# A change to a kernel

A Trainium2 kernel in Tile. Each change is traced through the code before it is run; then its result is given, and at the end why.

## The inputs

From the reference program:

~~~python
D_MODEL = 1024
BATCH = 1
SEQ = 1024
DEPTH = 2
N_MIXERS = 2
Q_BLOCK = 128
EPS = 1e-6
POS_OFFSET_MAX = 4096
MLA_HEADS = 16
MLA_NOPE = 64
MLA_ROPE = 32
MLA_V = 64
MLA_Q_RANK = 384
MLA_KV_RANK = 256
ROPE_BASE = 10000.0
MLA_GATE = MLA_HEADS * MLA_V
MLA_IN = MLA_Q_RANK + MLA_KV_RANK + MLA_ROPE + MLA_GATE
DIFF_HD = 64
DIFF_HEADS = D_MODEL // (2 * DIFF_HD)
DIFF_W = DIFF_HEADS * 2 * DIFF_HD
DIFF_IN = 4 * DIFF_W
N_MLA = (DEPTH + 1) // 2
N_DIFF = DEPTH // 2
kernel_name = "hybrid_mla_diffattn_adaln_encoder"
_drawn_inputs = setup_inputs
def setup_inputs(seed: int = 0) -> dict:
    key = jax.random.key(seed)
    ks = jax.random.split(key, 24)
    f32 = jnp.float32
    D = D_MODEL
    def nrm(k, shape, fan_in):
        return jax.random.normal(k, shape, f32) * (fan_in ** -0.5)
    def gain(k, shape):
        return 1.0 + 0.02 * jax.random.normal(k, shape, f32)
    x = jax.random.normal(ks[0], (BATCH, SEQ, D), f32)
    c = jax.random.normal(ks[1], (BATCH, D), f32)
    offs = jax.random.randint(ks[2], (BATCH, 1), 0, POS_OFFSET_MAX, dtype=jnp.int32)
    positions = (offs + jnp.arange(SEQ, dtype=jnp.int32)[None, :]).astype(jnp.int32)
    return {
        "x": x,
        "c": c,
        "positions": positions,
        "ada_w": nrm(ks[3], (DEPTH, D, 3 * D), D),
        "ada_b": 0.02 * jax.random.normal(ks[4], (DEPTH, 3 * D), f32),
        "norm_g": gain(ks[5], (DEPTH, D)),
        "mla_w_in": nrm(ks[6], (N_MLA, D, MLA_IN), D),
        "mla_q_norm_g": gain(ks[7], (N_MLA, MLA_Q_RANK)),
        "mla_w_q_up": nrm(ks[8], (N_MLA, MLA_Q_RANK, MLA_HEADS * (MLA_NOPE + MLA_ROPE)), MLA_Q_RANK),
        "mla_kv_norm_g": gain(ks[9], (N_MLA, MLA_KV_RANK)),
        "mla_w_kv_up": nrm(ks[10], (N_MLA, MLA_KV_RANK, MLA_HEADS * (MLA_NOPE + MLA_V)), MLA_KV_RANK),
        "mla_w_o": nrm(ks[11], (N_MLA, MLA_GATE, D), MLA_GATE),
        "diff_w_in": nrm(ks[12], (N_DIFF, D, DIFF_IN), D),
        "diff_lq1": 0.1 * jax.random.normal(ks[13], (N_DIFF, DIFF_HD), f32),
        "diff_lk1": 0.1 * jax.random.normal(ks[14], (N_DIFF, DIFF_HD), f32),
        "diff_lq2": 0.1 * jax.random.normal(ks[15], (N_DIFF, DIFF_HD), f32),
        "diff_lk2": 0.1 * jax.random.normal(ks[16], (N_DIFF, DIFF_HD), f32),
        "diff_head_g": gain(ks[17], (N_DIFF, 2 * DIFF_HD)),
        "diff_w_o": nrm(ks[18], (N_DIFF, DIFF_W, D), DIFF_W),
        "final_g": gain(ks[19], (D,)),
    }
def setup_inputs(seed=0):
    import zlib
    import numpy as np
    out = dict(_drawn_inputs(seed))
    spreads = {}
    factors = {'ada_b': 2.768,
     'norm_g': 5.533,
     'mla_q_norm_g': 8.0,
     'mla_kv_norm_g': 8.0,
     'diff_lq1': 3.784,
     'diff_lk1': 5.814,
     'diff_lq2': 3.726,
     'diff_lk2': 5.218,
     'diff_head_g': 8.0,
     'final_g': 2.822}
    for name, (base, spread) in spreads.items():
        noise = np.random.default_rng([zlib.crc32(name.encode()), seed]).standard_normal(out[name].shape)
        drawn = base * np.exp(spread * noise) if base else spread * noise
        out[name] = __import__('jax').numpy.asarray(drawn.astype(out[name].dtype))
    for name, factor in factors.items():
        out[name] = (out[name] * factor).astype(out[name].dtype)
    return out
~~~

## The kernel

This version passes the check below. Parts that the changes do not touch are left out, as marked.

~~~python
import math
from contextlib import ExitStack
import concourse.bass as bass
import concourse.tile as tile
from concourse import mybir
from concourse.masks import make_identity
F32 = mybir.dt.float32
F32R = mybir.dt.float32r
I32 = mybir.dt.int32
AF = mybir.ActivationFunctionType
ALU = mybir.AluOpType
AX = mybir.AxisListType
PSUM = bass.MemoryType.PSUM
DRAM = bass.MemoryType.DRAM
P = 128
# ... lines 16 to 46 left out
def body(tc, x, c, positions, ada_w, ada_b, norm_g, mla_w_in, mla_q_norm_g, mla_w_q_up,
         mla_kv_norm_g, mla_w_kv_up, mla_w_o, diff_w_in, diff_lq1, diff_lk1, diff_lq2,
# ... lines 49 to 51 left out
    with ctx:
# ... lines 53 to 55 left out
        psp = ctx.enter_context(tc.tile_pool(name="ps", bufs=2, space=PSUM))
# ... lines 57 to 64 left out
        def S_():
            return psp.tile([P, 2, 512], F32, tag="S", name=nm("S"))
        def T_():
            return psp.tile([P, 512], F32, tag="T", name=nm("T"))
        def A_():
            return psp.tile([P, 512], F32, tag="A", name=nm("A"))
# ... lines 71 to 74 left out
        V, A, G, T = nc.vector, nc.scalar, nc.gpsimd, nc.tensor
        f = lambda ap: ap.bitcast(F32)
        def hi(eng, o, i):
            if eng == "A":
                A.activation(o, i, AF.Copy)
            elif eng == "V":
                V.tensor_copy(o, i)
            else:
                G.tensor_scalar(o, i, 1.0, 1.0, op0=ALU.mult, op1=ALU.mult)
        def lo(eng, o, i, h):
            (V if eng == "V" else G).tensor_tensor(o, i, f(h), op=ALU.subtract)
        def rsqrt_steps(v, y, t):
            V.tensor_scalar(y.bitcast(I32), v.bitcast(I32), 1, None, op0=ALU.logical_shift_right)
            yield 1
            V.tensor_scalar(y.bitcast(I32), y.bitcast(I32), -1.0, 1597463007.0, op0=ALU.mult, op1=ALU.add)
            yield 1
            for _ in range(3):
# ... lines 92 to 95 left out
                V.scalar_tensor_tensor(y, t, 1.5, y, op0=ALU.add, op1=ALU.mult)
# ... lines 97 to 102 left out
        def mm3(ps, pairs, lh, ll, rh, rl):
            n = len(pairs)
            for i, k in enumerate(pairs):
# ... lines 106 to 108 left out
        class Rows:
# ... lines 110 to 112 left out
            def alloc(self, hf, js=range(4)):
                for j in js:
                    for z in range(2):
                        self.t[z, hf, j] = page((P, 2, 512), F32R, self.name)
            def half(self, z, k, hf):
                return self.t[z, hf, k // 2][:, k % 2, :]
            def tile(self, z, k, st):
                return self.half(z, k, st // 4)[:, (st % 4) * P:(st % 4 + 1) * P]
# ... lines 121 to 143 left out
        def small_columns():
            A.activation(ce, crow, AF.Tanh, scale=0.5)
            V.tensor_scalar(ce, ce, 0.5, 0.5, op0=ALU.mult, op1=ALU.add)
            V.tensor_tensor(ce, ce, crow, op=ALU.mult)
            tp = T_()
            T.transpose(tp[:, 0:8], ce, ident[0:8, 0:8])
            V.tensor_copy(cT, tp[:, 0:8])
            tp = T_()
# ... lines 152 to 158 left out
            tp = T_()
# ... lines 160 to 162 left out
        def norm_rows(src, e):
            norm_scale(src, row_sums(src), e)
# ... lines 165 to 169 left out
        def norm_scale(src, ss, e):
            ms = cl(4, "ms")
            V.tensor_scalar(ms, ss, 1.0 / D, EPS, op0=ALU.mult, op1=ALU.add)
            r = rsqrt(ms, 4)
            for j in range(4):
                (V if e[j % len(e)] == "V" else G).tensor_scalar(src[j], src[j], r[:, j:j + 1], 1.0, op0=ALU.mult, op1=ALU.mult)
        def transpose4(xn, kt, ps=T_):
            tp = ps()
            for j in range(4):
                T.transpose(tp[:, j * P:(j + 1) * P], xn[j][:, kt * P:(kt + 1) * P], ident)
            return tp
        def ada_acc(layer, part):
            def load(k):
                w = page(name="adaw")
                nc.sync.dma_start(w, ada_w[layer, k * P:(k + 1) * P, part * D:(part + 1) * D])
                return w
            ws = []
            for k in range(8 + AHEAD):
# ... lines 188 to 193 left out
                elif k > 0:
                    V.scalar_tensor_tensor(acc, ws[k], cT[:, k:k + 1], acc, op0=ALU.mult, op1=ALU.add)
                yield acc if k >= 0 else 1
        def ada_red(acc, red, part):
            for j in range(2):
                tp = T_()
                for i in range(4):
                    T.transpose(tp[:, i * P:(i + 1) * P], acc[:, (4 * j + i) * P:(4 * j + i + 1) * P], ident)
                V.tensor_reduce(red[:, part, 4 * j:4 * j + 4], tp.rearrange("p (a b) -> p a b", b=P),
                                axis=AX.X, op=ALU.add)
        def ada_cols(layer, accs):
            for part in range(2):
                for acc in ada_acc(layer, part):
                    yield
                accs.append(acc)
        def ada_cols_end(layer, accs, res):
            red = cst([P, 2, 8], f"ada{layer}")
            for part in range(2):
                ada_red(accs[part], red, part)
                yield
            b, a = red[:, 0, :], red[:, 1, :]
            V.tensor_tensor(red.rearrange("p a b -> p (a b)"), red.rearrange("p a b -> p (a b)"), ab[layer], op=ALU.add)
            V.scalar_tensor_tensor(a, a, 1.0, ng[layer], op0=ALU.add, op1=ALU.mult)
            res += [a, b]
        def ada_gate(layer):
            for acc in ada_acc(layer, 2):
                yield
            g = page(name="gate")
            nc.sync.dma_start(g[0:1, :], ada_b[layer:layer + 1, 2 * D:3 * D])
            yield
            V.tensor_tensor(acc[0:1, :], acc[0:1, :], g[0:1, :], op=ALU.add)
            yield
            for j in range(2):
                tp = A_()
# ... lines 228 to 243 left out
        def wsplit(raws, kn):
            tiles = []
            for raw in raws:
                shape = (P, kn, D // kn)
                h_, l_ = page(shape, F32R, "wh"), page(shape, F32R, "wl")
                hi("V", h_, raw)
# ... lines 250 to 252 left out
        def silu_of(ps, o, n):
            e = page(name="sig")[:, 0:n]
            A.activation(e, ps, AF.Tanh, scale=0.5)
            V.tensor_scalar(e, e, 0.5, 0.5, op0=ALU.mult, op1=ALU.add)
            V.tensor_tensor(o, ps, e, op=ALU.mult)
        def wo_load(w, k):
            raw = page(name="woraw")
            nc.sync.dma_start(raw, w[k * P:(k + 1) * P, :])
            return raw
        def wo_split(raw, e):
            h_, l_ = page(dt=F32R, name="woh"), page(dt=F32R, name="wol")
            hi(e, h_, raw)
            lo("P", l_, raw, h_)
            return h_, l_
        def o_split(oT, og, hf, k):
            src = og[k][:, hf * 512:(hf + 1) * 512]
            hi("A", oT.half(0, k, hf), src)
            lo("V", oT.half(1, k, hf), src, oT.half(0, k, hf))
        def out_k(ps, st, oT, wo, k, ns=(0, 1)):
            for n in ns:
                cn = slice(n * 512, (n + 1) * 512)
                o = ps[n] if isinstance(ps, tuple) else ps[:, n]
                T.matmul(o, oT.tile(0, k, st), wo[k][0][:, cn], start=k == 0, stop=False)
                T.matmul(o, oT.tile(0, k, st), wo[k][1][:, cn], start=False, stop=False)
                T.matmul(o, oT.tile(1, k, st), wo[k][0][:, cn], start=False, stop=k == 7)
        def out_mm(ps, st, oT, wo, ks):
            for n in range(2):
                for k in ks:
                    out_k(ps, st, oT, wo, k, (n,))
        def project_out(st, oT, wo, gate, res, o, ps=None):
            if ps is None:
                ps = S_()
                out_mm(ps, st, oT, wo, range(8))
            if isinstance(ps, tuple):
                for n in range(2):
                    sl = slice(n * 512, (n + 1) * 512)
                    V.tensor_tensor(o[:, sl], ps[n], gate[:, sl], op=ALU.mult)
            else:
                V.tensor_tensor(o, ps.rearrange("p a b -> p (a b)"), gate, op=ALU.mult)
            G.tensor_tensor(o, o, res, op=ALU.add)
        def pump(g, n=1):
            for _ in range(n):
                if next(g, 0) == 0:
                    return
        NL = LAT // 2
# ... lines 298 to 305 left out
        hT = Rows("hT")
        acc3 = []
        half = lambda ps, n: (ps[n][:, 0:NL] if isinstance(ps, tuple) else ps[:, n, 0:NL])
        def lat_mm(ps, st, ks):
            for n in range(2):
                for k in ks:
                    o = half(ps, n)
                    T.matmul(o, hT.tile(0, k, st), wlat(k, n, 0), start=k == 0, stop=False)
                    T.matmul(o, hT.tile(0, k, st), wlat(k, n, 1), start=False, stop=False)
                    T.matmul(o, hT.tile(1, k, st), wlat(k, n, 0), start=False, stop=k == 7)
        def ada_load(c):
            ws = []
            for kk in range(2):
                for part in (0, 1):
                    w = page((P, 4, 256), name="adaw")
                    nc.sync.dma_start(w, ada_w[0, kk * 512:(kk + 1) * 512, part * D + c * 256:part * D + (c + 1) * 256]
# ... lines 322 to 324 left out
        def wlat_load(c, ws):
            for kt in (2 * c, 2 * c + 1):
                w = page((P, 2, NL), name="wlat")
                nc.sync.dma_start(w.rearrange("p a b -> p (a b)"), mla_w_in[0, kt * P:(kt + 1) * P, 0:LAT])
                ws.append(w)
            return ws
        def ada_sums(c, ws):
            acc = accs[c] = page((P, 2, 256), name="acc")
            for k in range(8):
                for part in (0, 1):
                    w, a = ws[2 * (k // 4) + part][:, k % 4], acc[:, part]
                    if k == 0:
                        V.tensor_scalar(a, w, cT[:, 0:1], None, op0=ALU.mult)
                    else:
                        V.scalar_tensor_tensor(a, w, cT[:, k:k + 1], a, op0=ALU.mult, op1=ALU.add)
                yield 1
        def lat_weights(c, ws):
            for kt in (2 * c, 2 * c + 1):
                w = ws[4 + kt - 2 * c]
                for n in range(2):
                    hi("A", wlat(kt, n, 0), w[:, n])
                    lo("P", wlat(kt, n, 1), w[:, n], wlat(kt, n, 0))
        def ada_turn(c):
            tp = T_()
# ... lines 349 to 351 left out
        def ada_columns(c, tp):
            cs = slice(2 * c, 2 * c + 2)
            V.tensor_reduce(ab0[:, :, cs], tp.rearrange("p (q a b) -> p q a b", q=2, b=P), axis=AX.X, op=ALU.add)
            V.tensor_tensor(ab0[:, :, cs], ab0[:, :, cs], ab[0].rearrange("p (a b) -> p a b", b=8)[:, :, cs], op=ALU.add)
            V.scalar_tensor_tensor(ab0[:, 1, cs], ab0[:, 1, cs], 1.0, ng[0][:, cs], op0=ALU.add, op1=ALU.mult)
        def h0_tiles(c):
            for hf in range(2):
                hT.alloc(hf, (c,))
                for kt in (2 * c, 2 * c + 1):
                    sl = slice(hf * 512, (hf + 1) * 512)
                    t = page((P, 512), name="ht")
                    a, b = ab0[:, 1, kt:kt + 1], ab0[:, 0, kt:kt + 1]
                    A.activation(hT.half(0, kt, hf), xnT[kt][:, sl], AF.Identity, scale=a, bias=b)
                    A.activation(t, xnT[kt][:, sl], AF.Identity, scale=a, bias=b)
                    yield lambda kt=kt, hf=hf, t=t: lo("P" if kt % 2 or hf else "V", hT.half(1, kt, hf), t, hT.half(0, kt, hf))
# ... lines 367 to 372 left out
        with tc.manual_schedule(engines=MAN):
# ... lines 374 to 381 left out
            norm_scale(xt[0:4], ss[0], "VP")
            for hf in range(2):
                for kt in range(8):
                    o, tp = xnT[kt][:, hf * 512:(hf + 1) * 512], transpose4(xt[4 * hf:4 * hf + 4], kt, A_ if kt & 2 else T_)
                    if kt % 2 and hf == 0:
# ... lines 387 to 389 left out
                    if hf == 0 and kt == 3:
                        norm_scale(xt[4:8], ss[1], "VP")
# ... lines 392 to 394 left out
            acc3 += [S_(), S_(), (A_(), A_())]
            for c_ in range(4):
# ... lines 397 to 399 left out
                pump(sums, 1)
                ada_columns(c_, tp)
                lat_weights(c_, ws[c_])
                for fn in h0_tiles(c_):
                    pump(sums, 2)
                    fn()
                pump(sums, 9)
# ... lines 407 to 412 left out
        for i, v in enumerate(INV_FREQ):
# ... lines 414 to 417 left out
        for i, off in enumerate((0.25, 0.0)):
            kk, r = tr[:, 3], tr[:, 1 + i]
            V.tensor_scalar(kk, ang, 0.5 / math.pi, off, op0=ALU.mult, op1=ALU.add)
            V.tensor_scalar(kk, kk, ROUND, None, op0=ALU.add)
            V.tensor_scalar(kk, kk, ROUND, None, op0=ALU.subtract)
            src = ang
            for p in two_pi_parts():
                V.scalar_tensor_tensor(r, kk, -p, src, op0=ALU.mult, op1=ALU.add)
                src = r
            if off:
                V.tensor_scalar(r, r, 0.5 * math.pi, None, op0=ALU.add)
# ... lines 429 to 433 left out
        def latents(st):
# ... lines 435 to 440 left out
            else:
                ps = S_()
                lat_mm(ps, st, range(8))
            t = page((P, LAT), name="lat")
            if isinstance(ps, tuple):
                for n in range(2):
                    V.tensor_copy(t[:, n * NL:(n + 1) * NL], half(ps, n))
# ... lines 448 to 460 left out
            G.tensor_tensor(krs[:, j, 16:32], tmp[:, 32:48], tmp[:, 48:64], op=ALU.add)
        def lat_norm(hf):
            lat, sq, sk, krs = lats[hf]
            ms = cl(8, "msl")
            V.tensor_scalar(ms[:, 0:4], sq, 1.0 / QR, EPS, op0=ALU.mult, op1=ALU.add)
            V.tensor_scalar(ms[:, 4:8], sk, 1.0 / KVR, EPS, op0=ALU.mult, op1=ALU.add)
# ... lines 467 to 471 left out
            for i in range(5):
                tp = transpose4(lat, i, A_ if i % 2 else T_)
# ... lines 474 to 477 left out
                A.activation(latH[i][:, sl], tp, AF.Copy, scale=g)
                V.scalar_tensor_tensor(latL[i][:, sl], tp, g, f(latH[i][:, sl]), op0=ALU.mult, op1=ALU.subtract)
            tp = T_()
# ... lines 481 to 485 left out
            hi("A", Kh[0][NOPE:QK0, sl], tp[0:ROPE, :])
            V.tensor_tensor(Kl[0][NOPE:QK0, sl], tp[0:ROPE, :], f(Kh[0][NOPE:QK0, sl]), op=ALU.subtract)
        og = {}
        OGD = drp.tile([8, P, D], F32, name="OGD")
        def gate_load(m):
            og[m] = page(name="og")
            nc.sync.dma_start(og[m], OGD[m])
        def gate_tile(w):
# ... lines 494 to 496 left out
            ps = S_()
            for hf in range(2):
                mm3(ps[:, hf], range(8), lambda k: wh(k, al), lambda k: wlo(k, al),
                    lambda k: hT.half(0, k, hf), lambda k: hT.half(1, k, hf))
# ... lines 501 to 510 left out
        def trig_T(reps):
            res = []
            for rep in reps:
                dst = page(name="trigT")
                for hf in range(2):
                    tp = A_() if hf else T_()
# ... lines 517 to 519 left out
                res.append(dst)
            return res
# ... lines 522 to 531 left out
        def rope_split(raws):
            rwh, rwl = page((P, 3, 2, 8, 16), F32R, "rwh"), page((P, 3, 2, 8, 16), F32R, "rwl")
            for pr, raw in enumerate(raws):
                for X in range(2):
                    s_ = raw[:, :, :, NOPE + X * 16:NOPE + X * 16 + 16]
                    d_ = slice(2 * pr, 2 * pr + 2)
                    hi("P", rwh[:, :, X, d_, :], s_)
# ... lines 539 to 541 left out
        def rope_half(g, w, hf):
            sl = slice(hf * 512, (hf + 1) * 512)
            px = []
            for X in range(2):
                ps = A_()
# ... lines 547 to 556 left out
            G.tensor_tensor(m[:, 1], m[:, 1], m2[:, 1], op=ALU.add)
            hi("A", rh, m)
# ... lines 559 to 571 left out
        def v_split(raw):
            w = page((P, 2, 2, 256), F32R, "vw")
            for k in range(2):
                o = lambda z: w[:, z, k].rearrange("p (a b) -> p a b", b=64)
                hi("P", o(0), raw[:, k, :, 64:128])
                lo("P", o(1), raw[:, k, :, 64:128], o(0))
            return w
        def v_rows(qd, s2, psum=A_):
# ... lines 580 to 590 left out
            for i in range(4):
                t = Vt[4 * qd + i]
                hi("A", t[:, 2 * s2:2 * s2 + 2, 0:64], pv[:, :, i])
# ... lines 594 to 607 left out
        def qk_split(raw, kraw):
            qw = page((P, 2, 3, 2, 64), F32R, "qw")
            hi("P", qw[:, 0], raw[:, :, :, 0:64])
            lo("P", qw[:, 1], raw[:, :, :, 0:64], qw[:, 0])
            kw = page((P, 2, 2, 2, 64), F32R, "kw")
            hi("P", kw[:, 0], kraw[:, :, :, 0:64])
            lo("P", kw[:, 1], kraw[:, :, :, 0:64], kw[:, 0])
            return (lambda z, k: qw[:, z, k].rearrange("p a b -> p (a b)")), (lambda z, k: kw[:, z, k].rearrange("p a b -> p (a b)"))
        def q_half(pr, qw, hf, psum=A_):
# ... lines 617 to 619 left out
            for i in range(2):
# ... lines 621 to 625 left out
                A.activation(q[0:64, 0], src, AF.Copy, scale=SC0)
# ... lines 627 to 629 left out
        def k_half(pr, kw, hf, psum=A_):
# ... lines 631 to 633 left out
            for i in range(2):
                b = (2 * pr + i) % 3
                src = ps[i * 64:(i + 1) * 64, :]
                hi("A", Kh[b][0:64, sl], src)
# ... lines 638 to 641 left out
        def transpose_unit(p, pth, ptl, j, n):
            tp = T_()
            for i in range(4):
                kt = 4 * n + i
                T.transpose(tp[:, i * P:(i + 1) * P], p[:, kt * P:(kt + 1) * P], ident)
            return tp
        def split_unit(tp, pth, ptl, j, n):
            src = tp.rearrange("p (a b) -> p a b", b=P)
            o = slice(j * P, (j + 1) * P)
            hi("A", pth[n][:, :, o], src)
            V.tensor_tensor(ptl[n][:, :, o], src, f(pth[n][:, :, o]), op=ALU.subtract)
        class Unit0:
            def __init__(self, u):
                self.h, self.qt = divmod(u, 8)
            def scores(self):
# ... lines 657 to 659 left out
                self.ps = S_()
# ... lines 661 to 668 left out
            def softmax(self):
                l = cl(1, "l", 4)
                p = self.p = page(name="p")
                A.activation(p.rearrange("p (a b) -> p a b", b=512), self.ps, AF.Exp, bias=self.m, accum_out=l)
# ... lines 673 to 686 left out
        def pv0(h, ch):
            v = Vt[h]
            ps = A_()[:, 0:256]
            for z, t in enumerate((ch.h, ch.l)):
                for kt in range(8):
                    T.matmul(ps, v[:, kt, :], t[kt // 4][:, kt % 4, :], start=z + kt == 0, stop=z == 1 and kt == 7)
            return ps
        def out0(h, qc, ps):
# ... lines 695 to 699 left out
            V.tensor_tensor(t[r, :], ps[r, :], t[r, :], op=ALU.add)
            G.tensor_tensor(og[h // 2][r, sl], t[r, :], og[h // 2][r, sl], op=ALU.mult)
        fill = {}
        def at(step, fn):
            fill.setdefault(step, []).append(fn)
        W0 = {}
        for pr in range(1, H0 // 2):
            b = 16 * (pr - 1)
            at(b + 12, lambda pr=pr: gate_load(pr))
            at(b + 3, lambda pr=pr: W0.update({pr: qk_load(pr)}))
            at(b + 5, lambda pr=pr: W0.update({pr: qk_split(*W0[pr])}))
            for i, (which, hf) in enumerate((("k", 0), ("k", 1), ("q", 0), ("q", 1))):
                if which == "k":
                    at(b + 7 + 2 * i, lambda pr=pr, hf=hf: k_half(pr, W0[pr][1], hf))
                else:
                    at(b + 7 + 2 * i, lambda pr=pr, hf=hf: q_half(pr, W0[pr][0], hf))
        for qd in range(1, H0 // 4):
            b = 32 * qd - 16
            at(b - 3, lambda qd=qd: Vw.update({qd: v_load(qd)}))
            at(b - 1, lambda qd=qd: Vw.update({qd: v_split(Vw[qd])}))
            for i, s in enumerate((1, 3, 5, 15)):
                at(b + s, lambda qd=qd, i=i: v_rows(qd, i))
# ... lines 722 to 736 left out
        def dist_tile(qt, kph, kpl):
            d = page(name="dist")
            V.tensor_scalar(d, kph, posT[:, 8 + qt:9 + qt], 65536.0, op0=ALU.subtract, op1=ALU.mult)
            V.scalar_tensor_tensor(d, kpl, posT[:, 16 + qt:17 + qt], d, op0=ALU.subtract, op1=ALU.add)
            return d
        def lambda_load():
            lp = page((1, 8, 64), name="lrow")
            for i, ap in enumerate((diff_lq1, diff_lk1, diff_lq2, diff_lk2)):
                nc.sync.dma_start(lp[:, i, :], ap[0:1, :])
            return lp
        def lambda_row(lp):
            lsum, ltmp = cst([1, 2], "lsum"), lp[:, 4:6]
            for i in range(2):
                V.tensor_tensor(ltmp[:, i], lp[:, 2 * i], lp[:, 2 * i + 1], op=ALU.mult)
            V.tensor_reduce(lsum, ltmp, axis=AX.X, op=ALU.add)
            yield
            A.activation(lsum, lsum, AF.Exp)
            yield
            nlam1 = cst([1, 1], "nlam1")
            V.tensor_tensor(nlam1, lsum[:, 1:2], lsum[:, 0:1], op=ALU.subtract)
            V.tensor_scalar(nlam1, nlam1, -LINIT, None, op0=ALU.add)
            yield nlam1
        for st in range(5):
            latents(st)
        w = wsplit(*raws[0])
        raws.append(gload(1))
        reps = trig_rep()
        latents(5)
        lat_norm(0)
        latents(6)
        latents(7)
        accs1 = []
        def ada_all():
            yield from ada_cols(1, accs1)
            yield from ada_gate(0)
        ada = ada_all()
        rw, qraws, stores = None, None, []
        for m in range(8):
            if m == 6:
                qw, kw = qk_split(*qkw)
                Vw[0] = v_split(vw)
            raws.append(gload(m + 2))
            if m in (0, 3):
                qraws = rope_load(m // 3)
            pump(ada, 2)
            for fn in stores:
                fn()
            stores = []
            wn = wsplit(*raws[m + 1]) if m + 1 < 8 else None
            o = gate_tile(w)
            stores.append(lambda m=m, o=o: nc.sync.dma_start(OGD[m], o))
            pump(ada, 3)
            w = wn
            if m == 1:
                lat_norm(1)
                cosT, sinT = trig_T(reps)
            if m in (1, 4):
                rw = rope_split(qraws)
            elif m in (2, 3, 5, 6):
                g, hf = divmod(m - 2 - (m > 4), 2)
                stores.append(lambda t=rope_half(g, rw, hf): rope_store(*t))
            if m == 4:
                vw, qkw = v_load(0), qk_load(0)
            if m == 6:
                for i in (1, 2):
                    Kh.append(page((QK0, D), F32R, "Kh"))
                    Kl.append(page((QK0, D), F32R, "Kl"))
                    nc.sync.dma_start(f(Kh[i][NOPE:QK0, :]), f(Kh[0][NOPE:QK0, :]))
                    nc.sync.dma_start(f(Kl[i][NOPE:QK0, :]), f(Kl[0][NOPE:QK0, :]))
                for hf in range(2):
                    k_half(0, kw, hf, T_)
                for hf in range(2):
                    q_half(0, qw, hf)
        for fn in stores:
            fn()
        gate_load(0)
        for i in range(4):
            v_rows(0, i, T_ if i % 2 else A_)
        NU = 8 * H0
        units = [Unit0(u) for u in range(NU)]
        chunks = [Chunk() for _ in range(NU // 2)]
        wo, wor, oT = [], [], Rows("oT")
        once = {}
        gg = ada_gate(1)
        for i in range(16):
            at(34 + 2 * i, lambda: pump(gg))
        at(NU - 2, lambda: once.update(gate=row_load(GD[0])))
        at(24, lambda: once.update(lp=lambda_row(lambda_load())))
        for i in range(3):
            at(27 + 2 * i, lambda: once.update(lam=next(once["lp"])))
        at(58, lambda: once.update(rows=key_rows_load()))
        at(60, lambda: once.update(keys=key_rows(*once["rows"])))
        for i in range(8):
            at(62 + 4 * i, lambda i=i: once.update(d=dist_tile(i, *once["keys"])))
            at(63 + 4 * i, lambda: A.activation(once["d"], once["d"], AF.Abs))
            at(64 + 4 * i, lambda i=i: nc.sync.dma_start(DD[i], once["d"]))
        ada1 = ada_cols_end(1, accs1, ab1)
# ... lines 834 to 844 stand in the diff
                if u + 2 < NU:
# ... lines 846 to 858 stand in the diff
                    units[u + 2].maximum()
                if 0 <= u < NU:
                    chunks[u // 2].split(units[u], tps)
                if done:
                    out0(ch // 4, ch % 4, ps)
                for fn in fill.get(u, ()):
                    fn()
        A1, B1 = ab1
        X1 = drp.tile([D, D], F32, name="X1")
        OD = drp.tile([H1, P, D], F32, name="OD")
        hT = Rows("hT")
        def res_tile(src, st):
            t = page(name="res")
            nc.sync.dma_start(t, src[st * P:(st + 1) * P, :])
# ... lines 873 to 890 stand in the diff
                self.h = h
                self.kk, self.v, self.qq = None, None, [None] * 2
        heads = [Head(h) for h in range(H1)]
        COLS = {"Q": 0, "K": D, "V": 2 * D, "G": 3 * D}
        def block_load(kind, h):
            raw = page((P, 8, P), name="wblk")
            c0 = COLS[kind] + h * P
            nc.sync.dma_start(raw, diff_w_in[0, :, c0:c0 + P].rearrange("(j p) n -> p j n", p=P))
            return raw
        def block_split(raw):
            h_, l_ = page((P, 8, P), F32R, "wbh"), page((P, 8, P), F32R, "wbl")
            hi("V", h_, raw)
            lo("P", l_, raw, h_)
            return h_, l_
        def block_mm(ps, w, hf, ks):
            for k in ks:
                a, b = hT.half(0, k, hf), hT.half(1, k, hf)
                T.matmul(ps, w[0][:, k], a, start=k == 0, stop=False)
                T.matmul(ps, w[0][:, k], b, start=False, stop=False)
                T.matmul(ps, w[1][:, k], a, start=False, stop=k == 7)
        def k_done(hd, hf, ps):
            if hf == 0:
                hd.kk = [page(dt=F32R, name="KK") for _ in range(2)]
            sl = slice(hf * 512, (hf + 1) * 512)
            for c_ in range(2):
                r, q = slice(c_ * 64, (c_ + 1) * 64), slice(64 - c_ * 64, 128 - c_ * 64)
                hi("A", hd.kk[c_][r, sl], ps[r, :])
            yield
            for c_ in range(2):
                r, q = slice(c_ * 64, (c_ + 1) * 64), slice(64 - c_ * 64, 128 - c_ * 64)
                t = hd.kk[c_]
                V.tensor_tensor(t[q, sl], ps[r, :], f(t[r, sl]), op=ALU.subtract)
        def q_done(hd, hf, ps):
            if hf == 0:
                hd.ql = page(dt=F32R, name="QL")
            t = hd.qq[hf] = page((P, 2, 512), F32R, "QQ")
            sl = slice(hf * 512, (hf + 1) * 512)
            sc = 0.125 * 2.0 ** (hd.h + 1)
            for c_ in range(2):
                r, q = slice(c_ * 64, (c_ + 1) * 64), slice(64 - c_ * 64, 128 - c_ * 64)
                A.activation(t[r, c_], ps[r, :], AF.Copy, scale=sc)
                A.activation(t[q, c_], ps[r, :], AF.Copy, scale=sc)
            yield
            for c_ in range(2):
                r = slice(c_ * 64, (c_ + 1) * 64)
                V.scalar_tensor_tensor(hd.ql[r, sl], ps[r, :], sc, f(t[r, c_]), op0=ALU.mult, op1=ALU.subtract)
        def v_done(hd, hf, ps):
            hd.vt = page((P, 512), name="vt")
            A.activation(hd.vt, ps, AF.Copy)
            yield
        def v_turn(hd, hf):
            tp = T_()
            for i in range(4):
                T.transpose(tp[:, i * P:(i + 1) * P], hd.vt[:, i * P:(i + 1) * P], ident)
            if hf == 0:
                hd.v = [page((P, 8, P), F32R, "V1") for _ in range(2)]
            src = tp.rearrange("p (a b) -> p a b", b=P)
            o = slice(4 * hf, 4 * hf + 4)
            hi("A", hd.v[0][:, o], src)
            V.tensor_tensor(hd.v[1][:, o], src, f(hd.v[0][:, o]), op=ALU.subtract)
        def g_done(hd, hf, ps):
            if hf == 0:
                hd.g = page(name="GT")
            g = hd.g[:, hf * 512:(hf + 1) * 512]
            A.activation(g, ps, AF.Tanh, scale=0.5)
            yield
            V.tensor_scalar(g, g, 0.5, 0.5, op0=ALU.mult, op1=ALU.add)
            V.scalar_tensor_tensor(g, ps, hg, g, op0=ALU.mult, op1=ALU.mult)
        DONE = {"Q": q_done, "K": k_done, "V": v_done, "G": g_done}
        o_split(oT, og, 0, 7)
        res = res_tile(x[0], 0)
        x1 = []
        oT.alloc(1)
        for st in range(4):
            rn = res_tile(x[0], st + 1)
            x1.append(out_rows0(st, res))
            res = rn
            for k in (2 * st, 2 * st + 1):
                o_split(oT, og, 1, k)
        nlam = cst([P, 1], "nlam")
        tp = T_()
# ... lines 972 to 978 stand in the diff
        for st in range(4, 8):
            rn = res_tile(x[0], st + 1) if st < 7 else None
            if 4 < st < 7:
                raws.append(block_load(FIRST[st - 5], 0))
            if st > 5:
                wb.append(block_split(raws[st - 6]))
            x1.append(out_rows0(st, res))
            res = rn
# ... lines 987 to 997 stand in the diff
                if hf == 0 and i == 1:
                    h1_half(xn, 1)
        class Unit1:
            def __init__(self, u):
                self.u = u
                self.h, self.qt = divmod(u, 8)
                self.ps, self.p, self.m = [None] * 2, [None] * 2, [None] * 2
            def scores(self, c_):
                hd = heads[self.h]
                q, k = hd.qq[self.qt // 4], hd.kk[c_]
                sl = slice((self.qt % 4) * P, (self.qt % 4 + 1) * P)
                r = slice(c_ * 64, (c_ + 1) * 64)
                ps = self.ps[c_] = S_()
                for n in range(2):
                    kn = slice(n * 512, (n + 1) * 512)
                    T.matmul(ps[:, n], q[:, c_, sl], k[:, kn], start=True, stop=False)
                    T.matmul(ps[:, n], hd.ql[r, self.qt * P:(self.qt + 1) * P], k[r, kn], start=False, stop=True)
            def maximum(self, c_):
                m = self.m[c_] = cl(1, "m1", 6)
                p = self.p[c_] = page(name="p")
                V.tensor_tensor_reduce(out=p, in0=self.ps[c_].rearrange("p a b -> p (a b)"), in1=dist[self.u],
                                       op0=ALU.subtract, op1=ALU.max, scale=1.0, scalar=-3.0e38, accum_out=m)
                V.tensor_scalar(m, m, -(2.0 ** -(self.h + 1)), None, op0=ALU.mult)
            def exp(self, c_):
                p = self.p[c_]
                if c_ == 1:
                    self.l1 = cl(1, "l1", 4)
                A.activation(p, p, AF.Exp, bias=self.m[c_], scale=2.0 ** -(self.h + 1),
                             accum_out=L0[self.h][:, self.qt:self.qt + 1] if c_ == 0 else self.l1)
            def ratio(self):
                V.reciprocal(self.l1, self.l1)
                V.scalar_tensor_tensor(self.l1, L0[self.h][:, self.qt:self.qt + 1], nlam, self.l1, op0=ALU.mult, op1=ALU.mult)
            def combine(self):
                p0, p1 = self.p
                G.tensor_scalar(p1, p1, self.l1, 1.0, op0=ALU.mult, op1=ALU.mult)
                G.tensor_tensor(p0, p0, p1, op=ALU.add)
                self.p = p0
        def pv1(acc, h, ch):
            v = heads[h].v
            ps = acc[:, 0:256]
            for j, (z, t) in enumerate(((0, ch.h), (1, ch.h), (0, ch.l))):
                for k in range(8):
                    T.matmul(ps, v[z][:, k, :], t[k // 4][:, k % 4, :], start=j + k == 0, stop=j == 2 and k == 7)
        def out1(h, qc, t):
            tp = T_()
# ... lines 1043 to 1048 left out
        def finish1(h):
            ss, l0, o = SS[h], L0[h], O1[h]
            ms, t, y = cl(8, "oms"), cl(8, "ort"), cl(8, "ory")
            V.tensor_tensor(ms, l0, l0, op=ALU.mult)
            yield 1
            V.tensor_scalar(ss, ss, 1.0 / P, None, op0=ALU.mult)
            yield 1
            V.scalar_tensor_tensor(ms, ms, EPS, ss, op0=ALU.mult, op1=ALU.add)
            yield 1
            yield from rsqrt_steps(ms, y, t)
            for qt in range(8):
                V.tensor_scalar(o[:, qt], o[:, qt], y[:, qt:qt + 1], None, op0=ALU.mult)
                if qt % 2:
                    yield 1
        def finish1b(h):
            o, g = O1[h], heads[h].g
            for n in range(2):
                tp = T_()
                for i in range(4):
                    T.transpose(tp[:, i * P:(i + 1) * P], o[:, 4 * n + i], ident)
                sl = slice(n * 512, (n + 1) * 512)
                V.tensor_tensor(g[:, sl], tp, g[:, sl], op=ALU.mult)
            if h < 6:
                nc.sync.dma_start(OD[h], g)
            else:
                og[h] = g
        og, O1, SS, L0, dist = {}, {}, {}, {}, {}
        wo, wor, oT = [], [], Rows("oT")
        NU = 8 * H1
        units = [Unit1(u) for u in range(NU)]
        chunks = [Chunk() for _ in range(NU // 2)]
        blocks = [("V", 0)]
        for h in range(1, H1):
            blocks += [("K", h), ("Q", h), ("V", h), ("G", h - 1)]
        blocks.append(("G", H1 - 1))
        NB = len(blocks)
        def dist_load(u):
# ... lines 1086 to 1091 stand in the diff
        LATE = 2 * NB - 1
        SH = -1
        DOUBLE = (48,51,54,57,)
        starts, nu = {}, 0
        for u in range(-1, NU + 1):
            n = 2 if u in DOUBLE else 1
            starts[u] = list(range(nu, nu + n))
            nu += n
        with tc.manual_schedule(engines=MAN):
            fin = iter(())
            pend, turn, outs = iter(()), None, None
            for u in range(-1, NU + 1):
                nxs = [units[v] for v in starts[u] if v < NU]
                for nx in nxs:
                    dist_load(nx.u + 2)
                b, hf = divmod(u + 1, 2)
                if hf == 1 and b + 2 < NB:
                    raws[b + 2] = block_load(*blocks[b + 2])
# ... lines 1110 to 1118 stand in the diff
                    A.activation(t, outs[2][:, 0:256], AF.Copy)
                for nx in nxs[:1]:
                    nx.maximum(0)
                    nx.exp(0)
                cur = 0 <= u < NU
                if cur:
                    tps = chunks[u // 2].transposes(units[u])
# ... lines 1126 to 1131 stand in the diff
                if cur:
                    chunks[u // 2].split(units[u], tps)
                for nx in nxs[1:]:
                    nx.scores(0)
                    nx.scores(1)
                    for c_ in range(2):
                        nx.maximum(c_)
                        nx.exp(c_)
                    nx.ratio()
                    nx.combine()
                next(pend, 0)
                blk = b < NB
                if blk:
                    kind, h = blocks[b]
                    ps = A_()
                    block_mm(ps, wb[b], hf, range(8))
                if turn:
                    v_turn(*turn)
                    turn = None
                if outs:
                    out1(outs[0], outs[1], t)
                    outs = None
                pump(fin, 4)
                if cur and u % 8 == 5 and u > 8:
                    pump(fin, 99)
                    finish1b(u // 8 - 1)
                if blk:
                    pend = DONE[kind](heads[h], hf, ps)
                    if kind == "V":
                        turn = heads[h], hf
                    if hf == 0 and b + 1 < NB:
                        wb[b + 1] = block_split(raws[b + 1])
                if cur and u % 2 == 1:
                    acc = A_()
                    pv1(acc, u // 8, chunks[u // 2])
                    outs = u // 8, (u // 2) % 4, acc
# ... lines 1168 to 1170 left out
                if 0 <= j < 4:
                    for k in (2 * j, 2 * j + 1):
                        wor.append(wo_load(diff_w_o[0], k))
                        if k < 6:
                            og[k] = page(name="og")
                            nc.sync.dma_start(og[k], OD[k])
                if j == 0:
                    oT.alloc(0, (0, 1))
                if j == 2:
                    oT.alloc(0, (2, 3))
                if 1 <= j < 4:
                    for k in (2 * j - 2, 2 * j - 1):
                        wo.append(wo_split(wor[k], "A"))
                        o_split(oT, og, 0, k)
                if j == 2:
                    part = [S_(), S_()]
                if j >= 2:
                    for k in (2 * j - 4, 2 * j - 3):
                        for st in range(2):
                            if k < 6:
                                out_k(part[st], st, oT, wo, k)
        kd = min(6, 2 * (NU - LATE - SH) - 2)
        fg = page(name="fg")
        nc.sync.dma_start(fg, final_g.unsqueeze(0).to_broadcast([P, D]))
        part.append((A_(), A_()))
        wo.append(wo_split(wor[6], "A"))
        wo.append(wo_split(wor[7], "A"))
        for k in range(8):
# ... lines 1199 to 1202 left out
            if k >= 6:
                o_split(oT, og, 0, k)
            for st in range(3):
                if st == 2 or k >= kd:
                    out_k(part[st], st, oT, wo, k)
        oT.alloc(1)
        for k in range(8):
            o_split(oT, og, 1, k)
        gate = row_load(GD[1])
        def rows_norm(st, o):
            ss = cl(1, "fss")
            A.activation(junk, o, AF.Square, accum_out=ss)
            V.tensor_scalar(ss, ss, 1.0 / D, EPS, op0=ALU.mult, op1=ALU.add)
# ... lines 1216 to 1218 left out
        res, last = res_tile(X1, 0), None
        for st in range(7):
            rn = res_tile(X1, st + 1)
            o = page(name="x2")
            project_out(st, oT, wo, gate, res, o, part[st] if st < 3 else None)
            res = rn
# ... lines 1225 to 1227 left out
        ps, ss, o = (A_(), A_()), cl(2, "fs2"), page(name="x2")
        for n in range(2):
            sl = slice(n * 512, (n + 1) * 512)
            for k in range(8):
                out_k(ps, 7, oT, wo, k, (n,))
            if n == 0:
                rows_norm(*last)
            V.tensor_tensor(o[:, sl], ps[n], gate[:, sl], op=ALU.mult)
            V.tensor_tensor(o[:, sl], o[:, sl], res[:, sl], op=ALU.add)
            A.activation(junk[:, sl], o[:, sl], AF.Square, accum_out=ss[:, n:n + 1])
            (G if n == 0 else V).tensor_tensor(o[:, sl], o[:, sl], fg[:, sl], op=ALU.mult)
        V.tensor_tensor(ss[:, 0:1], ss[:, 0:1], ss[:, 1:2], op=ALU.add)
        V.tensor_scalar(ss[:, 0:1], ss[:, 0:1], 1.0 / D, EPS, op0=ALU.mult, op1=ALU.add)
        r = rsqrt(ss[:, 0:1], 1)
        A.activation(o[:, 0:512], o[:, 0:512], AF.Copy, scale=r)
# ... lines 1243 to 1246 left out
INS=['x','c','positions','ada_w','ada_b','norm_g','mla_w_in','mla_q_norm_g','mla_w_q_up','mla_kv_norm_g','mla_w_kv_up','mla_w_o','diff_w_in','diff_lq1','diff_lk1','diff_lq2','diff_lk2','diff_head_g','diff_w_o','final_g']
def kernel(**inputs):
# ... lines 1249 to 1255 left out
    for name in INS:
        a = np.ascontiguousarray(inputs[name])
        arrays[f"in_{name}_dram"] = a
        args.append(nc.dram_tensor(f"in_{name}_dram", a.shape, mybir.dt.from_np(a.dtype), kind="ExternalInput").ap())
    args.append(nc.dram_tensor("out_0_dram", (1,1024,1024), mybir.dt.float32, kind="ExternalOutput").ap())
# ... lines 1261 to 1264 left out
~~~

## The check

Each version is built for the chip and then run in the instruction-level simulator with its race detector on. The run must end, and the outputs must be finite and agree with the reference within bounds. A version can fail by a data race, a semaphore race, a deadlock, NaN or inf, wrong values, a read of memory that it has not written, or a refusal by the build. The simulator fills memory that was never written with NaN and refuses most reads of bytes that still belong to an earlier tile. Tile gives a tile its slot at its first write; tiles of one tag take their slots in the order in which the code first writes them, while other ready work may be reordered; a deadlock over slots is found when the kernel is built.

## Change 1, to the kernel above

~~~diff
--- before.py
+++ after.py
@@ -834,11 +834,11 @@
         for i in (26, 28, 30):
             at(i, lambda: pump(ada1))
         for k in range(8):
-            at(NU - 16 + 2 * k, lambda k=k: wor.append(wo_load(mla_w_o[0], k)))
-            at(NU - 15 + 2 * k, lambda k=k: wo.append(wo_split(wor[k], "A")))
-        at(NU - 4, lambda: oT.alloc(0))
+            at(NU - 24 + 2 * k, lambda k=k: wor.append(wo_load(mla_w_o[0], k)))
+            at(NU - 23 + 2 * k, lambda k=k: wo.append(wo_split(wor[k], "A")))
+        at(NU - 10, lambda: oT.alloc(0))
         for k in range(7):
-            at(NU - 4 + k // 2, lambda k=k: o_split(oT, og, 0, k))
+            at(NU - 10 + k // 2, lambda k=k: o_split(oT, og, 0, k))
         part = []
         with tc.manual_schedule(engines=MAN):
             for u in range(-2, NU + 2):
@@ -846,13 +846,17 @@
                     units[u + 2].scores()
                 if 0 <= u + 1 < NU:
                     units[u + 1].softmax()
-                if u == NU:
+                if u in (NU - 2, NU):
                     part.append(S_())
-                    out_mm(part[0], 0, oT, wo, range(7))
+                if u in (NU - 2, NU - 1):
+                    for k in (range(4) if u < NU - 1 else range(4, 7)):
+                        out_k(part[0], 0, oT, wo, k)
                 done = u % 2 == 0 and u >= 2
                 if done:
                     ch = u // 2 - 1
                     ps = pv0(ch // 4, chunks[ch])
+                if u == NU:
+                    out_mm(part[1], 1, oT, wo, range(7))
                 if 0 <= u < NU:
                     tps = chunks[u // 2].transposes(units[u])
                 if u + 2 < NU:
@@ -873,18 +877,22 @@
             return t
         def out_rows0(st, res):
             o = page(name="x1")
-            if st == 0:
-                out_mm(part[0], 0, oT, wo, (7,))
-            project_out(st, oT, wo, once["gate"], res, o, part[0] if st == 0 else None)
+            if st < 2:
+                out_mm(part[st], st, oT, wo, (7,))
+            project_out(st, oT, wo, once["gate"], res, o, part[st] if st < 2 else None)
             nc.sync.dma_start(X1[st * P:(st + 1) * P, :], o)
             return o
         def h1_half(xn, hf):
             hT.alloc(hf)
             for kt in range(8):
-                tp = transpose4(xn, kt)
+                tp = transpose4(xn, kt, (lambda: S_()[:, 0]) if not kt & 2 else T_)
                 t = page((P, 512), name="ht")
-                A.activation(t, tp, AF.Identity, scale=A1[:, kt:kt + 1], bias=B1[:, kt:kt + 1])
-                hi("V", hT.half(0, kt, hf), t)
+                if kt % 2 == 1:
+                    V.tensor_scalar(t, tp, A1[:, kt:kt + 1], B1[:, kt:kt + 1], op0=ALU.mult, op1=ALU.add)
+                    hi("A", hT.half(0, kt, hf), t)
+                else:
+                    A.activation(t, tp, AF.Identity, scale=A1[:, kt:kt + 1], bias=B1[:, kt:kt + 1])
+                    hi("V", hT.half(0, kt, hf), t)
                 lo("V" if kt % 2 else "P", hT.half(1, kt, hf), t, hT.half(0, kt, hf))
         class Head:
             def __init__(self, h):
@@ -972,7 +980,7 @@
         T.matmul(tp[:, 0:1], ones[0:1, :], once["lam"], start=True, stop=True)
         V.tensor_copy(nlam, tp[:, 0:1])
         xn = x1
-        norm_rows(xn, "P")
+        norm_rows(xn, "VP")
         x1 = []
         FIRST = ["K", "Q"]
         raws, wb = [], []
@@ -987,11 +995,11 @@
             if st == 4:
                 h1_half(xn, 0)
         xn = x1
-        norm_rows(xn, "P")
+        norm_rows(xn, "VVP")
         raws = {0: block_load("V", 0), 1: block_load("K", 1)}
         for hf in range(2):
-            for i, kind in enumerate(FIRST):
-                ps = S_()[:, 0]
+            for i, kind in enumerate(FIRST[:2 - hf]):
+                ps = A_()
                 block_mm(ps, wb[i], hf, range(8))
                 for _ in DONE[kind](heads[0], hf, ps):
                     pass
@@ -1086,6 +1094,7 @@
             if u < NU:
                 dist[u] = page(name="dist")
                 nc.sync.dma_start(dist[u], DD[u % 8])
+        wq = wb[1]
         wb = {0: block_split(raws[0])}
         for u in range(2):
             dist_load(u)
@@ -1110,9 +1119,14 @@
                 for nx in nxs:
                     if nx.qt == 0:
                         O1[nx.h], SS[nx.h], L0[nx.h] = page((P, 8, P), name="o"), cl(8, "oss", 3), cl(8, "l0", 3)
+                if u < 0:
+                    ps = A_()
+                    block_mm(ps, wq, 1, range(4))
                 for nx in nxs[:1]:
                     nx.scores(0)
                     nx.scores(1)
+                if u < 0:
+                    block_mm(ps, wq, 1, range(4, 8))
                 next(pend, 0)
                 if outs:
                     t = cl(256, "ot")
@@ -1126,6 +1140,9 @@
                 for nx in nxs[:1]:
                     nx.maximum(1)
                     nx.exp(1)
+                    if u < 0:
+                        pend = q_done(heads[0], 1, ps)
+                        next(pend)
                     next(pend, 0)
                     nx.ratio()
                     nx.combine()
~~~

### Trace

1. The diff, hunk by hunk.
 - Fill table: `wo_load` moves from NU-16+2k to NU-24+2k, `wo_split` from NU-15+2k to NU-23+2k, `oT.alloc(0)` from NU-4 to NU-10, and seven `o_split` calls to NU-10+k//2 (`page` tiles in SBUF).
 - First attention loop: `part[0]` is now taken at u=NU-2 and filled with k 0..3, then 4..6 at NU-1. `part[1]` is taken at NU and filled after `pv0` (PSUM tag S, two banks per tile).
 - `out_rows0`: rows 0 and 1 both finish from `part[st]`.
 - `h1_half`: transposes use S for kt 0, 1, 4, 5 and T otherwise. Odd kt gets its affine on Vector and its rounding copy on Scalar.
 - `norm_rows`: engine patterns "VP" and "VVP".
 - First projections: PSUM tag A, and Q of half 1 is dropped from the loop.
 - `wq = wb[1]` is saved. At u=-1 the missing Q half is computed in an A tile, and `q_done` runs after `exp(1)`.

2. Fill order. The rope, nope and V shapes give 16 heads. With H0=16, NU=128. Loads run at 104, 106, ..., 118; splits at 105, ..., 119. `wor.append` for k precedes `wor[k]` by one step, so no index fails. At step 118 the list holds load 7, then `oT.alloc(0)`, then `o_split` for k=0 and 1, because `fill.setdefault(step, []).append(fn)` keeps registration order. The alloc therefore precedes its users.

3. Is `og[k]` final when split at 118..121? `out0` for chunk ch runs at u=2(ch+1). `og[6]` holds heads 12 and 13, and its last chunk is 4*13+3=55, at u=112. Its split is at NU-10+3=121. Smaller k finish earlier. `og[7]` is still split after the loop by `o_split(oT, og, 0, 7)`, and head 15's columns 0..511 end at chunk 61, u=124. No stale half is read.

4. Operands of the early `out_k`. At u=126, k 0..3 need `wo[0..3]`, split at 105..111, and oT k 0..3, split at 118 and 119. At u=127, k 4..6 need `wo[6]` (step 117) and oT k=6 (step 121). At u=128, `out_mm(part[1], 1, oT, wo, range(7))` needs the same set. All are written first.

5. S slots near the loop end. The S pool has two slots. `scores` of unit 127 is issued at u=125. `softmax` of unit 126 is at u=125 and of unit 127 at u=126. `part[0]` is first written at u=126 and takes the slot of unit 126, whose Exp was issued at u=125. `part[1]` is first written at u=128 and takes the slot of unit 127, whose Exp was issued at u=126. Neither wait points to a later instruction on a queue. No `scores` follows, since `u + 2 < NU` fails from 126. The slots then go free through `out_rows0(0)` and `(1)`, before row 2 asks for `S_()`.

6. Accumulation flags. For `part[0]`, k=0 starts each n, k=1..6 continue, and k=7 comes from `out_mm(part[st], st, oT, wo, (7,))` with `stop=k == 7`. The n halves are separate 2 KiB banks, so the k-outer order does not let one start clear the other's bits; the Trainium skill's PSUM page limits that clearing to one bank. `part[1]` receives the same eight k, and nothing is added twice.

7. Gate for the output. `once["gate"]` is loaded at NU-2=126 and is first used after the loop. Row 1 now uses `part[1]`, a tile and not a tuple, so the rearrange branch of `project_out` applies: [P, 2, 512] to 1024 columns, matching gate.

8. Page pressure. Does earlier `wo` and oT storage close a cycle? By u=121 the 16 wo pages and 8 oT pages are live with 8 og pages, the chunk tiles, p tiles and the V tile of head 15. Against that, K tiles of head 13 end at u=109 and of head 14 at u=117; `q_half` of the last pair is at 109; the V tile of head 14 ends at u=120. oT pages take slots in pairs, at each even k's first write (118..121). The earlier peak of the passing loop holds latents, K buffers and V tiles of two quads. The pool size is in lines left out, so the total cannot be formed and a slot cycle remains a residual risk.

9. `h1_half`. `S_()[:, 0]` is [P, 512], as T is; the transposes fill all four 128-column parts before either reader. `V.tensor_scalar(t, tp, A1[...], B1[...], ...)` has one PSUM tensor input and two fp32 pointer scalars, which is legal, and computes the same affine as Identity. `hi("A", ...)` writes the F32R half, and `lo("V", ...)` subtracts that stored value from t. Both paths give t minus the rounded t. Each tile has its consumers directly after it, so S slots are returned before the next is needed.

10. Norm patterns. `e[j % len(e)]` gives V,P,V,P and V,V,P,V. Both engines work on SBUF rows, and any letter other than V selects G. No PSUM operand reaches GpSimd.

11. First projections. `FIRST[:2 - hf]` is K,Q for hf=0 and K for hf=1. At hf=0, i=1 still exists, so `h1_half(xn, 1)` runs before K half 1. A_ tiles are one bank wide and `DONE` is drained each time, so two slots suffice. `hd.ql` and `qq[0]` exist after Q half 0; `qq[1]` is still None.

12. Does the name `wq` hold Q's weights? `wb.append(block_split(raws[st - 6]))` runs for st=6 and 7: index 0 is K, index 1 is Q. The save stands before `wb = {0: ...}`, so it is Q.

13. Iteration u=-1. `starts[-1]` is [0]. TensorE issues block k 0..3 to the A tile, then both scores of unit 0, then k 4..7. Scores write S banks, so the open group in A is untouched. Unit 0 reads `hd.qq[0]` and ql columns 0..127, both written. `q_done(heads[0], 1, ps)`: `next(pend)` allocates `qq[1]` and runs four activations; `next(pend, 0)` writes ql columns 512..1023 and returns 0. The later default calls return 0 also. `ps` is then rebound to a new `A_()` for block V; the generator keeps the old tile. Two A slots hold both.

14. First use of `qq[1]`. `q = hd.qq[self.qt // 4]` reaches index 1 at qt=4, unit 4, issued at u=3. The write is issued at u=-1. Columns of ql for unit 4 start at 512, also written. The K tiles cover both halves before the loop.

15. Queue cycle at u=-1? The A engine's `qq[1]` writes wait for block k 7, which waits on hT, wq and an A slot drained by the earlier K and Q steps, and stands behind both scores on TensorE's queue. `exp(1)` precedes them and waits on scores, issued before k 4..7. Everything points backward. The two wq pages live a little longer, at a point before O1, chunks and second-head tiles accumulate.

16. Weighing. No wrong index, stale name or PSUM over-allocation was found. The riskiest new access is the first read of `heads[0].qq[1]`, closed by `pend = q_done(heads[0], 1, ps)` followed by the two `next` calls at u=-1. The main open point is page slots around u=118..121, where a failure would be a deadlock found in the build. The printed lines favour a run that ends with correct values.

Verdict before the run: it passes the check (chance of passing: 80 in 100).

### Result

The version passed the check.

## Why change 1 passed

A near version read memory that it had not written, or went out of bounds:

~~~text
RuntimeError: Attempt to read data for sbuf tensor oT_1639_8274 (id: 1095) accessed memory that's potentially conflicting with
  - woraw_1611_8179 (line 64, 
~~~

From that version to this one (the hunks that bear on the fault; 6 others are left out):

~~~diff
--- before.py
+++ after.py
@@ -836,9 +835,9 @@
             at(i, lambda: pump(ada1))
         for k in range(8):
-            at(NU - 16 + 2 * k, lambda k=k: wor.append(wo_load(mla_w_o[0], k)))
-            at(NU - 15 + 2 * k, lambda k=k: wo.append(wo_split(wor[k], "A")))
-        at(NU - 4, lambda: oT.alloc(0))
+            at(NU - 24 + 2 * k, lambda k=k: wor.append(wo_load(mla_w_o[0], k)))
+            at(NU - 23 + 2 * k, lambda k=k: wo.append(wo_split(wor[k], "A")))
+        at(NU - 10, lambda: oT.alloc(0))
         for k in range(7):
-            at(NU - 4 + k // 2, lambda k=k: o_split(oT, og, 0, k))
+            at(NU - 10 + k // 2, lambda k=k: o_split(oT, og, 0, k))
         part = []
         with tc.manual_schedule(engines=MAN):
~~~

The place most easily broken is the early filling of `part[0]`. Callbacks registered with `at` run at the end of iteration u, after the `out_k` calls of the same iteration. With NU=128, u=127 runs `out_k` for k 4..6, so the high and low halves for k=6 must be split by u=126. The line `at(NU - 10 + k // 2, lambda k=k: o_split(oT, og, 0, k))` splits k=6 at 121, and k 0..3, needed at u=126, at 118 and 119.

The near version has the same `out_k` lines but `NU - 4 + k // 2`. There k=0..3 are split at 124 and 125 and k=4, 5 at 126, all in time, while k=6 is split at 127, after its matmuls were issued. The pages for k 6 and 7 (j=3) had no write before that read. The message says that a read of an `oT` tile met bytes potentially conflicting with a `woraw` tile, which fits; that this tile is the k=6 page is likely, as the message does not name k. The old kernel first used k=6 at u=NU, one step after the split at NU-1.

The deciding rule is the code's order within an iteration, with the simulator's refusal of bytes owned by another tile.

The trace in hindsight. The forecast was right. Step 4 decided it: `wo[6]` at 117 and oT k=6 at 121, before u=127; the recount agrees. It did not spell out that `fill` runs last in an iteration, though its margin of six steps covers that. Step 8 rested on a left-out pool size and only guessed that the earlier peak was larger; the result settles that no slot cycle stops the build. Steps 13 and 15, on the two A slots and the queue order at u=-1, hold on the printed lines, and the run bears them out in the simulator. The chip was not run.

To carry over. When matmuls are moved earlier into a loop with a table of deferred callbacks, compare for each k the step of the write with that of the read, and treat an equal step as too late if the callbacks run at the iteration's end.
